# A change to a kernel

A Trainium2 kernel in raw Bass. Each change is traced through the code before it is run; then its result is given, and at the end why.

## The inputs

From the reference program:

~~~python
D_MODEL = 1024
BATCH = 1
SEQ = 512
DEPTH = 1
MEM_LEN = 256
HEAD_DIM = 64
ATTN_WIDTH = D_MODEL // 2
N_Q_HEADS = ATTN_WIDTH // HEAD_DIM
N_KV_HEADS = N_Q_HEADS // 4
Q_PER_KV = N_Q_HEADS // N_KV_HEADS
WINDOW = 128
BLOCK = 128
CONV_CH = D_MODEL // 4
CONV_WIDTH = 31
MEM_WIDTH = D_MODEL // 4
N_MEM_HEADS = MEM_WIDTH // HEAD_DIM
MIX_WIDTH = ATTN_WIDTH + CONV_CH + MEM_WIDTH
ROPE_THETA = 500000.0
ROPE_DIM = HEAD_DIM // 4
D_FF = 256 * math.ceil(8 * D_MODEL / 3 / 256)
EPS = 1e-6
Q_COLS = N_Q_HEADS * HEAD_DIM
KV_COLS = N_KV_HEADS * HEAD_DIM
GLU_COLS = 2 * CONV_CH
MQ_COLS = N_MEM_HEADS * HEAD_DIM
IN_COLS = Q_COLS + 2 * KV_COLS + GLU_COLS + MQ_COLS
SPLITS = [Q_COLS, Q_COLS + KV_COLS, Q_COLS + 2 * KV_COLS, Q_COLS + 2 * KV_COLS + GLU_COLS]
DEPTH_2 = 2
N_MIXERS = 2
N_HEADS = 16
N_KV_HEADS_2 = 4
GROUP = N_HEADS // N_KV_HEADS_2
IDX_HEADS = 8
IDX_DIM = 64
TOPK_MAX = 256
Q_BLOCK = 128
ROPE_THETA_2 = 10000.0
CONV_WIDTH_2 = 3
NORM_EPS = 1e-6
def setup_inputs(seed=0):
    out = dict(first_inputs(seed))
    for name, value in second_inputs(seed + 1).items():
        if name != "x":
            out[name + "_2"] = value
    return out
def setup_inputs(seed=0):
    import zlib
    import numpy as np
    out = dict(_drawn_inputs(seed))
    spreads = {}
    factors = {'g_q': 7.972,
     'g_k': 7.877,
     'sinks': 64.0,
     'b_dw': 3.859,
     'g_conv_ln': 2.918,
     'b_conv_ln': 8.0,
     'g_mem': 8.0,
     'g_mq': 8.0,
     'g_mk': 8.0,
     'norm1_g_2': 4.602,
     'norm2_g_2': 7.299,
     'attn_q_norm_g_2': 8.0,
     'attn_k_norm_g_2': 8.0,
     'idx_k_ln_g_2': 8.0,
     'idx_k_ln_b_2': 8.0}
    for name, (base, spread) in spreads.items():
        noise = np.random.default_rng([zlib.crc32(name.encode()), seed]).standard_normal(out[name].shape)
        drawn = base * np.exp(spread * noise) if base else spread * noise
        out[name] = __import__('jax').numpy.asarray(drawn.astype(out[name].dtype))
    for name, factor in factors.items():
        out[name] = (out[name] * factor).astype(out[name].dtype)
    return out
~~~

## The kernel

This version passes the check below. Parts that the changes do not touch are left out, as marked.

~~~python
import math
from contextlib import ExitStack
import concourse.bass as bass
from concourse import mybir
P = 128
T = 512
NT = T // P
D = 1024
KD = D // P
F = 2816
NF = F // P
EPS = 1e-6
# ... lines 13 to 22 left out
HD = 64
NEG = -1e30
TAPS = 31
# ... lines 26 to 50 left out
class Event:
    def __init__(self):
        self.tokens = None
        self.parked = []
# ... lines 55 to 82 left out
    def _push(self, t, gen, rank, need=None):
# ... lines 84 to 135 left out
        self.rank, self.n, self.after, self.fns, self.time, self.token = rank, n, after, fns, time, token
# ... lines 137 to 151 left out
    def add(self, after, fn, n=0, signal=True):
        fns = fn if isinstance(fn, list) else [fn]
        token = Token(self.sem) if signal else None
        self.tasks.n += 1
        self.pending.append(Item(self.tasks.rank, self.tasks.n, after, fns, self.fixed + self.per * n, token))
        return token
# ... lines 158 to 198 left out
    def __init__(self, tasks, items, after=()):
# ... lines 200 to 202 left out
    def take(self):
        e = Event()
        self.asked.append(e)
        self._serve()
        yield e
        return e.item, e.tokens
    def give(self, item, *tokens):
        self.free.append((item, list(tokens)))
        self._serve()
# ... lines 212 to 219 left out
class Acc:
    def __init__(self, bank, total, width):
        self.bank, self.total, self.width = bank, total, width
        self.n, self.done = 0, Event()
class Banks:
    def __init__(self, tasks, ps):
        self.tasks, self.ps = tasks, ps
# ... lines 227 to 230 left out
    def take(self, n=1):
        e = Event()
        self.asked.append((e, n))
        self._serve()
        yield e
        return e.item
    def _serve(self):
        while self.asked:
# ... lines 239 to 242 left out
            def cost(i):
                ts = [x.t for x in tokens_of(self.done[i:i + n])]
                t = 1e9 if None in ts else max(ts, default=0.0)
# ... lines 246 to 253 left out
    def give(self, b, *tokens):
        for j in range(b.i, b.i + b.n):
            self.held[j] = False
            self.done[j] = list(tokens)
        self._serve()
class Unit:
    def __init__(self, key, src, width, lo):
        self.key, self.src, self.width, self.lo = key, src, width, lo
class Stream:
# ... lines 263 to 268 left out
    def load(self, between):
        k = self.k
        for i, u in enumerate(self.units):
# ... lines 272 to 276 left out
            t = k.sp.dma(free, k.s_raw[s], k.counts, k.raw[:, s, :u.width], u.src, 4 * P * u.width)
            k.tasks.set(self.landed[i], t)
    def split(self):
        k = self.k
        for i, u in enumerate(self.units):
            if u.lo == "ada":
                continue
            w, free = yield from self.slots.take()
            yield self.landed[i]
            phase = PHASE.get(u.key[0], "ffn")
            k.tasks.rank = RANK["w_" + phase]
            raw = k.raw[:, i % NRAW, :u.width]
            hi, lo = k.whi[:, w, :u.width], k.wlo[:, w, :u.width]
            t_hi = k.act.add([self.landed[i], free], lambda e, hi=hi, raw=raw: e.activation(hi, raw, ACT.Copy), u.width)
            k.tasks.go(self.split_lo, i, u, w, raw, hi, lo, t_hi, free, rank=RANK["lo_" + phase])
    def split_lo(self, i, u, w, raw, hi, lo, t_hi, free):
# ... lines 293 to 295 left out
        t_lo = k.soonest([t_hi, self.landed[i], free], (k.dve, fn, u.width), (k.pool, fn, u.width))
# ... lines 297 to 310 left out
class Kernel:
# ... lines 312 to 362 left out
        self.banks = Banks(self.tasks, ctx.enter_context(nc.psum_tensor("ps", [P, 4096], F32)))
# ... lines 364 to 375 left out
    def soonest(self, after, *choices):
        q, fns, n = min(choices, key=lambda c: c[0].backlog(self.tasks.rank) + len(c[1]) * (c[0].fixed + c[0].per * c[2]))
        return [q.add(after, fn, n) for fn in fns]
    def add(self, after, out, a, b):
        fn = [lambda e: e.tensor_tensor(out, a, b, ALU.add)]
        n = out.free_size()
        return self.soonest(after, (self.dve, fn, n), (self.pool, fn, n))
    def weigh(self, after, p, by):
        n = p.shape[2]
        m = p.shape[1]
        return self.soonest(
            after,
            (self.pool, [lambda e: e.tensor_tensor(p, p, by.unsqueeze(2).to_broadcast([P, m, n]), ALU.mult)], 0.8 * m * n),
            (self.act, [lambda e, i=i: e.activation(p[:, i], p[:, i], ACT.Copy, scale=by[:, i:i + 1]) for i in range(m)], n),
# ... lines 390 to 393 left out
        def o(name, shape, dt=F32):
            size = 4
            for n in shape[1:]:
                size *= n
            t = self.sb(name, shape, dt, at=state[0])
            state[0] += (size + 31) // 32 * 32
            assert state[0] <= END, (name, state[0])
            return t
# ... lines 402 to 409 left out
    def load_row(self, r, src, after=()):
        e = self.row_tok[r] = Event()
        need = [self.row_free[r], list(after)]
        self.row_free[r] = []
        def load():
            yield need
            t = self.sp.dma(need, self.s_row[r], self.counts, self.row[r][:, :], src.partition_broadcast(P), 4 * P * D)
            self.tasks.set(e, t)
        self.tasks.go(load)
    def load_mod(self, r, l, cc, after=()):
# ... lines 420 to 426 stand in the diff
            fns.append(lambda e, a=a, b=b, st=st, sp=sp: e.matmul(out, a, b, start=st, stop=sp))
        return self.pe.add([list(after), [p[2] for p in pairs]], fns, n, last or signal)
# ... lines 429 to 431 left out
    def split(self, hi, lo, src, after):
        n = hi.free_size()
        t_hi = self.act.add(after, lambda e: e.activation(hi, src, ACT.Copy), n)
        yield t_hi
        t_lo = self.dve.add([after, t_hi], lambda e: e.tensor_tensor(lo, src, hi.bitcast(F32), ALU.subtract), n)
        return [t_hi, t_lo]
# ... lines 438 to 446 left out
    def half(self, tt, c, ps, tok, scale, shift, old, read):
        cs = slice(512 * c, 512 * c + 512)
# ... lines 449 to 473 left out
    def first_squares(self, tt):
        hold = self.hold[tt]
        yield self.x_tok[tt], hold
        for c in range(2):
            cs = slice(512 * c, 512 * c + 512)
# ... lines 479 to 482 left out
    def norm(self, tt, shift):
# ... lines 484 to 488 left out
        parts, reads, fronts = ([Event(), Event()] for _ in range(3))
        self.tasks.set(self.xt[tt], parts)
# ... lines 491 to 498 left out
        need = [t, hold, sq, x_tok]
        for half in range(2):
            self.tasks.go(self.norm_half, tt, half, shift, hold.item, need, parts[half], reads[half], fronts[half])
        yield reads
        self.xn.give(hold.item, reads)
    def norm_half(self, tt, half, shift, xn, need, done, read, front):
        cs = slice(512 * half, 512 * half + 512)
        cols = slice(tt * P, tt * P + P)
        k4 = slice(4 * half, 4 * half + 4)
# ... lines 508 to 517 left out
        bank = yield from self.banks.take()
# ... lines 519 to 522 left out
        src = bank.ap.rearrange("p (k t) -> p k t", k=4)
        s = yield from self.split(self.xh[:, k4, cols], self.xl[:, k4, cols], src, [t_t])
# ... lines 525 to 531 left out
    def give(self, bank, read):
        yield read
        self.banks.give(bank, read)
    def fm(self, groups, halves, on_done):
# ... lines 536 to 538 left out
        for t0, t1 in spans:
            cols = slice(t0 * P, t1 * P)
            xt = self.xt[t0:t1]
            for g, keys in enumerate(groups):
# ... lines 543 to 545 left out
                for kh, key in enumerate(keys):
# ... lines 547 to 549 left out
                    for j in range(2):
                        out = banks[g].ap[:, T * j + t0 * P:T * j + t1 * P]
                        for k in range(4):
                            kd = 4 * kh + k
                            c = slice(256 * k + P * j, 256 * k + P * j + P)
                            ends[j] = end = self.mm(
# ... lines 556 to 569 left out
    def tok_proj(self, groups, lhs, unit, scale, shift, started=None):
# ... lines 571 to 575 left out
        def product(kk, tt, c, signal):
            ready = self.w.ready[unit(kk)]
            ah, al, split = lhs(kk)
            cols = slice(tt * P, tt * P + P)
            wc = slice(512 * c, 512 * c + 512)
            yield [ready, split]
            _, wh, wl = ready.item
            return self.mm(
                banks[tt].ap[:, wc],
                [(ah[:, cols], wh[:, wc], [split, ready]),
# ... lines 586 to 601 left out
        for tt in range(NT):
# ... lines 603 to 614 left out
    def out_proj(self, name, y, scale, shift):
        old = self.new_norms()
        for c in range(2):
            for tt in range(NT):
                cols = slice(tt * P, tt * P + P)
# ... lines 620 to 623 left out
                for kk in range(KD):
# ... lines 625 to 627 left out
                    wc = slice(512 * (kk % 2), 512 * (kk % 2) + 512)
                    tok = self.mm(
# ... lines 630 to 644 left out
    def down(self, name, groups, h, scale, shift):
        split = {f: Event() for ks in groups for f in ks}
# ... lines 647 to 654 left out
        def split_h(g, free):
            for f in groups[g]:
# ... lines 657 to 659 left out
                toks = yield from self.split(hi, lo, self.ht[:, f, :], [h[f], free])
                self.tasks.set(split[f], toks)
        def started(g, tok):
            self.tasks.set(done[g], tok)
        def run(end):
            for g in range(1, len(groups)):
                self.tasks.go(split_h, g, [end] if g < 3 else [done[g - 2]], rank=RANK["split_h"])
            yield from self.tok_proj(groups, lambda f: home(f) + (split[f],), lambda f: (name, "d", f),
                                     scale, shift, started)
        return split, split_h, run
    def ffn(self, name, scale, shift, during=None, extra=None, kept={}):
        m0 = self.mark()
# ... lines 672 to 676 left out
        split, split_h, run = self.down(name, groups, h, scale, shift)
        self.tasks.go(split_h, 0, m0, rank=RANK["split_h"])
        own = Event()
        def borrow():
# ... lines 681 to 684 left out
            yield [split[f] for f in range(16, NF)]
            for b in bufs:
                self.xn.give(b[0], [split[f] for f in range(16, NF)])
# ... lines 688 to 717 left out
    def angles(self):
# ... lines 719 to 766 left out
        self.tasks.set(self.t_angles, t)
    def ada_setup(self):
# ... lines 769 to 774 left out
        self.t_angles = Event()
# ... lines 776 to 784 left out
    def ada_begin(self, l):
        m = self.mark()
        t_init = Event()
        self.ada_free = {"acc": [[m], [m]], "init": [t_init], "sum": [m], "gain": [m]}
# ... lines 789 to 794 left out
    def ada_step(self, key, raw, landed):
        _, l, cc, kd = key
        acc = self.ada_acc[cc % 2][:, :]
        cs = self.sm("c", kd)
        fr = self.ada_free
        if kd == 0:
# ... lines 801 to 807 left out
            yield t_b, self.t_c, fr["acc"][cc % 2]
            t = self.dve.add([landed, t_b, self.t_c, fr["acc"][cc % 2]], lambda e: e.scalar_tensor_tensor(
                acc, raw, cs, self.ada_init[:, :], ALU.mult, ALU.add), D)
            fr["init"] = [t]
        else:
            t = self.dve.add([landed, self.ada_t], lambda e: e.scalar_tensor_tensor(
                acc, raw, cs, acc, ALU.mult, ALU.add), D)
        self.ada_t = t
        if kd == KD - 1:
            self.tasks.go(self.ada_row, l, cc, t, acc)
        return t
    def ada_row(self, l, cc, t, acc):
        fr, s = self.ada_free, self.ada_sum
        e = Event()
        need, fr["sum"], fr["acc"][cc % 2] = fr["sum"], [e], [e]
        yield t, need
        t = self.pool.add([t, need], lambda e: e.partition_all_reduce(s[:, :], acc, P, RADD), 3130)
# ... lines 825 to 833 left out
    def head_norm(self, src, n, y, ms, tok, free, between=None):
        s3 = src.rearrange("p (h d) -> p h d", d=HD)
        y3 = y.rearrange("p (h d) -> p h d", d=HD)
        t = self.act.add([tok, free], lambda e: e.activation(y, src, ACT.Square, scale=HD ** -0.5), n * HD)
# ... lines 838 to 841 left out
        t = self.dve.add([t], lambda e: e.tensor_reduce(ms, y3, AX_X, ALU.add), n * HD)
# ... lines 843 to 845 left out
        t = self.dve.add([t, extra], lambda e: e.tensor_tensor(
            y3, s3, ms.unsqueeze(2).to_broadcast([P, n, HD]), ALU.mult), n * HD)
        return t
    def twice(self, buf, after):
        a, b = buf[:, :, 0, :], buf[:, :, 1, :]
        n = buf.shape[1] * HD
        return self.soonest(
            after,
            (self.dve, [lambda e: e.tensor_copy(b, a)], n / 2),
            (self.act, [lambda e: e.activation(b, a, ACT.Copy)], n),
        )
    def stacked(self, buf, heads, t, dst, free, lo=None):
        bank = yield from self.banks.take()
# ... lines 859 to 862 left out
        src = bank.ap[:, :n * P].rearrange("p (h t) -> p h t", t=P)
        t_hi = self.act.add([t_t, free], lambda e: e.activation(dst, src, ACT.Copy), n * P)
        yield t_hi
        if lo is None:
            t_lo = self.dve.add([t_t, t_hi], lambda e: e.tensor_tensor(
                dst[HD:P], src[HD:P], dst[HD:P].bitcast(F32), ALU.subtract), n * P)
        else:
            t_lo = self.dve.add([t_t, t_hi, free], lambda e: e.tensor_tensor(
                lo, src, dst.bitcast(F32), ALU.subtract), n * P)
        self.banks.give(bank, t_hi, t_lo)
        return [t_hi, t_lo], t_t
    def token_proj(self, tt, keys, rows, width, last, xh=None, xl=None, need=None):
        xh = self.xh if xh is None else xh
        xl = self.xl if xl is None else xl
        need = self.xt[tt] if need is None else need
        bank = yield from self.banks.take()
        cols = slice(tt * P, tt * P + P)
        tok = None
        for i, key in enumerate(keys):
# ... lines 882 to 884 left out
            for r in range(rows):
# ... lines 886 to 888 left out
                c = slice(width * r, width * r + width)
                end = r == rows - 1 or kd == KD - 1
                tok = self.mm(
                    bank.ap[:, :width],
# ... lines 893 to 896 left out
                )
            if last:
# ... lines 899 to 918 stand in the diff
        o, _ = yield from outs.take()
        bank = yield from self.banks.take()
        acc = acc_ev.item = Acc(bank, total, width)
        self.tasks.set(acc_ev)
        yield acc.done, free
        src = bank.ap[:, :width].rearrange("p (k t) -> p k t", k=hi.shape[1])
        s = yield from self.split(hi, lo, src, [acc.done, free])
        self.banks.give(bank, s)
        outs.give(o)
        for y in ys:
            self.tasks.set(y, s)
# ... lines 930 to 937 stand in the diff
        self.mem_buf = [None, None]
        self.mem_zero = Event()
        self.sq_ev = [Event(), Event()]
        for m in range(2):
# ... lines 942 to 949 stand in the diff
        buf, free = yield from self.xn.take()
        mx = buf[:, :]
# ... lines 952 to 966 left out
        cols = slice(m * P, m * P + P)
        toks = []
        for half in range(2):
            bank = yield from self.banks.take()
            k4 = slice(4 * half, 4 * half + 4)
            t = self.transposes(bank, [mx[:, k * P:k * P + P] for k in range(4 * half, 4 * half + 4)], [t4])
            yield t
            src = bank.ap.rearrange("p (k t) -> p k t", k=4)
            s = yield from self.split(self.memh[:, k4, cols], self.meml[:, k4, cols], src, [t, self.sq_ev])
            self.banks.give(bank, s)
            toks += s
        self.mem_buf[m] = (buf, t)
        self.tasks.set(self.mem_ev[m], toks)
    def mem_proj(self):
        for m in range(2):
            bank, tok = yield from self.token_proj(m, [("mem", i) for i in range(4)], 2, 512, m == 1,
                                                   self.memh, self.meml, self.mem_ev[m])
# ... lines 984 to 990 stand in the diff
        buf = xn[:, 256:768].rearrange("p (h a d) -> p h a d", h=4, a=2)
# ... lines 992 to 998 stand in the diff
        t = yield from self.head_norm(bank.ap[:, 0:256], 4, y, ms, tok, free, split_v)
        self.banks.give(bank, t, mv_ev[m])
        yield t
        t = self.pool.add([t, free], lambda e: e.tensor_tensor(
            buf[:, :, 0, :], y3, self.sm("gmk").unsqueeze(1).to_broadcast([P, 4, HD]), ALU.mult), 256)
        yield t
        t = self.twice(buf, [t])
        cols = slice(m * P, m * P + P)
        toks, t_t = yield from self.stacked(buf, range(4), t, mkh[:, :, cols], self.t_angles, mkl[:, :, cols])
        self.xn.give(xn, t_t)
        self.tasks.set(mk_ev[m], toks)
    def mix_tables(self, v):
        add = self.pool.add
        t0 = [self.t_angles, self.t_small, v["m0"]]
        yield t0
        for name, g, scale in (("q", "gq", HD ** -0.5), ("k", "gk", 1.0)):
# ... lines 1015 to 1018 left out
            for h in range(2):
                a, b = slice(8 * h, 8 * h + 8), slice(8 - 8 * h, 16 - 8 * h)
# ... lines 1021 to 1026 left out
        t = add(t0, lambda e: e.tensor_scalar(self.sm("gmq"), self.sm("gmq"), HD ** -0.5, None, ALU.mult), 100)
        t = add([t], lambda e: e.tensor_scalar(v["nsink"][:, :], self.sm("sinks"), -1.0, None, ALU.mult), 8)
        self.tasks.set(v["tab"], t)
    def rope16(self, v, tt, y, buf, n, name, after):
        C, S = v["C" + name], v["S" + name]
        out, tmp = buf[:, :, 0, :], buf[:, :, 1, :]
        y3 = y.rearrange("p (h d) -> p h d", d=HD)
        add = self.pool.add
        t = [add(after, lambda e: e.tensor_tensor(
            out, y3, C[:, tt, :].unsqueeze(1).to_broadcast([P, n, HD]), ALU.mult), n * HD)]
        for h in range(2):
            a, b = slice(8 * h, 8 * h + 8), slice(8 - 8 * h, 16 - 8 * h)
# ... lines 1039 to 1041 left out
    def mix(self):
        io, banks, tasks = self.io, self.banks, self.tasks
        pool, act, dve = self.pool, self.act, self.dve
        m0 = [self.mark(), [self.mod_tok[0, cc] for cc in range(6)]]
# ... lines 1046 to 1048 left out
        at_y = o.state[0]
        Y = Slots(tasks, [o(f"mixy{i}", [P, T]) for i in range(2)], m0)
# ... lines 1051 to 1058 stand in the diff
        v["Sq"], v["Sk"] = (o(n, [P, NT, 16]) for n in ("mixSq", "mixSk"))
        nsink = v["nsink"] = o("nsink", [P, 8])
        st = o("mixst", [P, 160])
# ... lines 1062 to 1068 stand in the diff
        z = self.sb("mixz", [P, NT, 256], F32, at=at_y)
        qs0 = self.sb("mixqs0", [P, 8, P], F32R, at=self.region + 4096)
        assert o.state[0] <= self.at_mem
        tz, t_mask = Event(), Event()
# ... lines 1073 to 1079 stand in the diff
                t = pool.add([t], lambda e, i=i, step=step, base=base, mult=mult: e.affine_select(
                    mask[:, i, :], mask[:, i, :], [[step, 256]], ALU.is_ge, NEG, base=base, channel_multiplier=mult), 100)
# ... lines 1082 to 1110 left out
        def on_u(g, bk, toks):
            first[g] = (bk, toks)
# ... lines 1113 to 1116 left out
        def conv(row_read):
            part = {}
            CT = Slots(tasks, [self.row["A"][:, 0:T], self.row["A"][:, T:2 * T]], row_read)
            def taps(j, q, acc, some, done):
                need = [t_h[j], tz, m1]
                for i in some:
                    yield need
                    yield q
                    src, wc = hp[:, j, i:i + T], self.sm("wdw", TAPS * j + i)
                    if i == some[0]:
                        add = self.sm("bdw", j) if i == 0 else 0.0
                        t = q.add(need, lambda e, src=src, wc=wc, add=add: e.tensor_scalar(
                            acc, src, wc, add, ALU.mult, ALU.add), T / 2)
                    elif q is dve:
                        t = q.add(need, lambda e, src=src, wc=wc: e.scalar_tensor_tensor(
                            acc, src, wc, acc, ALU.mult, ALU.add), 1.1 * T)
                    else:
                        tmp, fr = yield from CT.take()
                        t = self.soonest(
                            [t_h[j], tz, m1, fr],
                            (pool, [lambda e, src=src, wc=wc, tmp=tmp: e.tensor_scalar(tmp, src, wc, None, ALU.mult)], T / 2),
                            (act, [lambda e, src=src, wc=wc, tmp=tmp: e.activation(tmp, src, ACT.Copy, scale=wc)], T))
                        yield t
                        t = q.add([need, t], lambda e, tmp=tmp: e.tensor_tensor(acc, acc, tmp, ALU.add), T)
# ... lines 1141 to 1143 left out
            for j in range(2):
                for q, acc, some in ((dve, cacc[:, j, :], range(0, SPLIT)), (pool, cacc2[:, j, :], range(SPLIT, TAPS))):
                    part[j, q] = Event()
                    tasks.go(taps, j, q, acc, some, part[j, q], rank=RANK["taps"])
# ... lines 1148 to 1156 left out
            def normed(tt):
# ... lines 1158 to 1160 left out
                src = bank.ap[:, 0:256]
                s6, mv = st[:, 8 * tt:8 * tt + 6], st[:, 32 + 2 * tt:34 + 2 * tt]
                t = dve.add([t, m1], lambda e: e.bn_stats(s6, src), 256)
                t = dve.add([t], lambda e: e.bn_aggr(mv, s6), 30)
                yield t
                t = self.rstd(mv[:, 1:2], [t])
                yield t
                t = dve.add([t, [b[1] for b in ybuf]], lambda e: e.tensor_scalar(
                    z[:, tt, :], src, mv[:, 0:1], mv[:, 1:2], ALU.subtract, ALU.mult), 256)
# ... lines 1170 to 1174 left out
            for j in range(2):
# ... lines 1176 to 1182 left out
                toks = yield from self.split(self.xh[:, 4 + j, :], self.xl[:, 4 + j, :], ysil[:, j, :], [t, q_end])
                for tt in range(NT):
                    tasks.set(y_tok[4 + j, tt], toks)
        k_ev, v_ev, mq_ev, q_ev = ([Event() for _ in range(NT)] for _ in range(4))
        def kv_post(tt, bank, tok):
            y, fy = yield from Y.take()
# ... lines 1189 to 1195 stand in the diff
            t = yield from self.head_norm(bank.ap, 8, y[:, :], ms, tok, fy, split_v)
            banks.give(bank, t, v_ev[tt])
# ... lines 1198 to 1200 left out
            y3 = y[:, 256:512].rearrange("p (h d) -> p h d", d=HD)
            t_m = pool.add([t, fq, v["tab"]], lambda e: e.tensor_tensor(
                buf[:, 2:6, 0, :], y3, self.sm("gmq").unsqueeze(1).to_broadcast([P, 4, HD]), ALU.mult), 256)
# ... lines 1204 to 1206 left out
            cols = slice(tt * P, tt * P + P)
            toks, _ = yield from self.stacked(buf, [0, 1], t, kh2[:, :, cols], m0, kl2[:, :, cols])
            tasks.set(k_ev[tt], toks)
            toks, t_t = yield from self.stacked(buf, [2, 3, 4, 5], t, mqs[:, :, cols], m1)
            QR.give(buf, t_t)
            tasks.set(mq_ev[tt], toks)
        QS = Slots(tasks, [qs0, qs1], m0)
        def q_post(tt, bank, tok):
# ... lines 1215 to 1226 left out
            toks = []
            for half in range(2):
                h4 = slice(4 * half, 4 * half + 4)
                s, t_t = yield from self.stacked(buf, range(4 * half, 4 * half + 4), t, qs[:, h4, :], fs)
                toks += s
            QR.give(buf, t_t)
            q_ev[tt].item = qs
            tasks.set(q_ev[tt], toks)
        SP = [Slots(tasks, [(S[g], PB[g])], m1) for g in range(2)]
        MP = Slots(tasks, [(PM[i], st[:, 132 + 4 * i:134 + 4 * i], st[:, 134 + 4 * i:136 + 4 * i]) for i in range(2)], m1)
        pts = Slots(tasks, PT, m1)
        s_ev = Event()
        def sinks():
            yield m1, v["tab"]
            ts = [pool.add([m1, v["tab"]], lambda e, g=g: e.tensor_copy(
                S[g][:, :, 256:257], nsink[:, 4 * g:4 * g + 4].unsqueeze(2)), 4) for g in range(2)]
            tasks.set(s_ev, ts)
# ... lines 1244 to 1246 left out
        def window(tt, g):
            keys = slice(0, 256) if tt == 0 else slice((tt - 1) * P, (tt + 1) * P)
# ... lines 1249 to 1254 left out
            for pair in range(2):
                bank = yield from banks.take()
                for i in range(2):
                    h = 4 * g + 2 * pair + i
                    tok = self.mm(bank.ap[:, 256 * i:256 * i + 256],
# ... lines 1260 to 1276 left out
            t_p = self.weigh([t], pb[:, :, 0:256], sm)
            yield t_p, acc_ev[tt]
# ... lines 1279 to 1289 stand in the diff
            yield [sc_ev[tt, g] for g in range(2)]
            QS.give(q_ev[tt].item, [sc_ev[tt, g] for g in range(2)])
        def mem_att(pp, h):
            pr, side = h // 2, h % 2
            cols = slice(2 * pp * P, 2 * pp * P + 2 * P)
            (pb, nm, sm), fr = yield from MP.take()
            mq = mq_ev[2 * pp:2 * pp + 2]
            yield mk_ev, mq
            bank = yield from banks.take()
            for i in range(2):
                c = slice((2 * pp + i) * P, (2 * pp + i + 1) * P)
                tok = self.mm(bank.ap[:, 256 * i:256 * i + 256],
                              [(mqs[:, h, c], mkh[:, h, :], []), (mqs[:, h, c], mkl[:, h, :], [])],
                              True, True, [bank.free, mk_ev, mq])
# ... lines 1304 to 1313 left out
            yield t
            t_p = self.weigh([t], pb[:, :, :], sm)
# ... lines 1316 to 1324 stand in the diff
            MP.give((pb, nm, sm), read)
        yield from self.fm([[("u", g, kh) for kh in range(2)] for g in range(2)], True, on_u)
# ... lines 1327 to 1329 left out
        for tt in range(NT):
            bank, tok = yield from self.token_proj(tt, [("kvm", i) for i in range(4)], 2, 512, tt == NT - 1)
            tasks.go(kv_post, tt, bank, tok, rank=RANK["kv1"])
        def memory(pp):
            two = (2 * pp, 2 * pp + 1)
            cols = slice(two[0] * P, two[1] * P + P)
            for pr in range(2):
                acc_ev["m", pp, pr] = Event()
                tasks.go(self.attended, acc_ev["m", pp, pr], mouts, 4, 256, self.xh[:, 6 + pr:7 + pr, cols],
                         self.xl[:, 6 + pr:7 + pr, cols], [q_end[tt] for tt in two], [y_tok[6 + pr, tt] for tt in two], rank=RANK["out"])
                for h in (2 * pr, 2 * pr + 1):
# ... lines 1341 to 1343 left out
        for tt in range(NT):
# ... lines 1345 to 1347 left out
            cols = slice(tt * P, tt * P + P)
# ... lines 1349 to 1362 left out
    def dsa_tables(self, v):
        add = self.pool.add
# ... lines 1365 to 1367 left out
        for name, g, scale in (("q", "gq2", HD ** -0.5), ("k", "gk2", 1.0)):
            C, S = v["C" + name], v["S" + name]
            gb = self.sm(g).unsqueeze(1)
            t = add([v["m0"]], lambda e, g=g, scale=scale: e.tensor_scalar(
                self.sm(g), self.sm(g), scale, None, ALU.mult), 100)
            for h in range(2):
                a, b = slice(32 * h, 32 * h + 32), slice(32 - 32 * h, 64 - 32 * h)
                out.append(add([t, v["m0"]], lambda e, C=C, gb=gb, a=a: e.tensor_tensor(
                    C[:, :, a], cos, gb[:, :, a].to_broadcast([P, NT, 32]), ALU.mult), P))
                t1 = add([t, v["m0"]], lambda e, S=S, gb=gb, a=a, b=b: e.tensor_tensor(
                    S[:, :, a], sin, gb[:, :, b].to_broadcast([P, NT, 32]), ALU.mult), P)
# ... lines 1379 to 1383 left out
    def rope64(self, y, buf, n, C, S, after):
        add = self.pool.add
        y3 = y.rearrange("p (h d) -> p h d", d=HD)
        ts = [add(after, lambda e: e.tensor_tensor(
            buf[:, :, 0, :], y3, C.unsqueeze(1).to_broadcast([P, n, HD]), ALU.mult), n * HD)]
        for h in range(2):
            a, b = slice(32 * h, 32 * h + 32), slice(32 - 32 * h, 64 - 32 * h)
            ts.append(add(after, lambda e, a=a, b=b: e.tensor_tensor(
                buf[:, :, 1, a], y3[:, :, b], S[:, a].unsqueeze(1).to_broadcast([P, n, 32]), ALU.mult), n * 32))
        return add(ts, lambda e: e.tensor_tensor(buf[:, :, 0, :], buf[:, :, 0, :], buf[:, :, 1, :], ALU.add), n * HD)
    def rope_plain(self, q, src, out, tt, after):
        n = out.shape[1]
        s3 = src.rearrange("p (h d) -> p h d", d=HD)
        cb = self.cs2[:, 0, tt, :].unsqueeze(1).to_broadcast([P, n, 32])
        sb = self.cs2[:, 1, tt, :].unsqueeze(1).to_broadcast([P, n, 32])
        ts = []
        for h in range(2):
            a, b = slice(32 * h, 32 * h + 32), slice(32 - 32 * h, 64 - 32 * h)
            ts.append(q.add(after, lambda e, a=a: e.tensor_tensor(out[:, :, 0, a], s3[:, :, a], cb, ALU.mult), n * 32))
            ts.append(q.add(after, lambda e, a=a, b=b: e.tensor_tensor(
                out[:, :, 1, a], s3[:, :, b], sb, ALU.mult), n * 32))
        yield ts
        t = [self.pool.add(ts, lambda e, a=a, op=op: e.tensor_tensor(
            out[:, :, 0, a], out[:, :, 0, a], out[:, :, 1, a], op), n * 32)
            for a, op in ((slice(0, 32), ALU.subtract), (slice(32, 64), ALU.add))]
        yield t
        return ts, self.twice(out, t)
    def dsa(self):
        banks, tasks = self.banks, self.tasks
        pool, act, dve = self.pool, self.act, self.dve
        m0 = [self.mark(), self.front, [self.mod_tok[1, cc] for cc in range(6)]]
        v = {"m0": m0, "tab": Event()}
        o = self.region_alloc(self.region)
# ... lines 1417 to 1423 stand in the diff
            v[n] = o("dsa" + n, [P, NT, HD])
        st = o("dsast", [P, 160])
        wi = st[:, 128:160]
        Y = Slots(tasks, [(y, st[:, 88 + 8 * i:96 + 8 * i]) for i, y in enumerate(y_bufs)], m0)
        qs0 = o("dsaqs0", [P, 8, T], F32R)
# ... lines 1429 to 1435 stand in the diff
        REL = Slots(tasks, [ou(f"dsarel{i}", [P, T]) for i in range(2)], m0)
# ... lines 1437 to 1444 stand in the diff
                base[:, 384:512], base[:, 384:512], [[-1, P]], ALU.is_ge, NEG, base=0, channel_multiplier=1), P)
            tasks.set(t_base, t)
# ... lines 1447 to 1459 left out
        def idx_key(tt, bank, tok, read):
            src = bank.ap[:, 256:320]
            s6, mv = st[:, 8 * tt:8 * tt + 6], st[:, 32 + 2 * tt:34 + 2 * tt]
            yield tok, m0
            t = dve.add([tok, m0], lambda e: e.bn_stats(s6, src), 64)
# ... lines 1465 to 1468 left out
            t = dve.add([t], lambda e: e.bn_aggr(mv, s6), 8)
            yield t
            t_r = self.rstd(mv[:, 1:2], [t])
# ... lines 1472 to 1474 left out
            t = dve.add([t, t_r, fy], lambda e: e.tensor_scalar(
                yk, src, mv[:, 0:1], mv[:, 1:2], ALU.subtract, ALU.mult), 64)
# ... lines 1477 to 1482 left out
            cols = slice(tt * P, tt * P + P)
            toks, t_t = yield from self.stacked(kr, [0], t, kih[:, :, cols], m0, kil[:, :, cols])
            Y.give((y, ms), t_t)
            tasks.set(ki_ev[tt], toks)
# ... lines 1487 to 1505 left out
        def index(tt):
# ... lines 1507 to 1511 left out
            def head(h, before, done):
                rel, fr = yield from REL.take()
                bank = yield from banks.take()
                tok = self.mm(bank.ap[:, :n], [(qi[:, h, :], kih[:, 0, :n], []), (qi[:, h, :], kil[:, 0, :n], [])],
# ... lines 1516 to 1548 left out
        k_ev, v_ev = ([Event() for _ in range(NT)] for _ in range(2))
        def kv_post(tt, bank, tok):
# ... lines 1551 to 1557 stand in the diff
            t = yield from self.head_norm(bank.ap[:, 0:256], 4, y[:, 0:256], ms[:, 0:4], tok, [fy, m0], split_v)
            banks.give(bank, t, v_ev[tt])
# ... lines 1560 to 1566 left out
            cols = slice(tt * P, tt * P + P)
            toks, t_t = yield from self.stacked(buf, range(4), t, kh2[:, :, cols], m0, kl2[:, :, cols])
            QR.give(buf, t_t)
            tasks.set(k_ev[tt], toks)
        q_ev = {(c, tt): Event() for c in range(2) for tt in range(NT)}
        q_end = [Event() for _ in range(NT)]
        def q_post(c, tt, bank, tok):
# ... lines 1574 to 1583 left out
            if c == 0:
                dst, free = qs0[:, :, tt * P:tt * P + P], m1
            else:
                dst, free = yield from QS.take()
            toks = []
            for half in range(2):
                s, t_t = yield from self.stacked(buf, range(4 * half, 4 * half + 4), t, dst[:, 4 * half:4 * half + 4, :], free)
                toks += s
            QR.give(buf, t_t)
            q_ev[c, tt].item = dst
            tasks.set(q_ev[c, tt], toks)
        SP = Slots(tasks, [(PB[i], st[:, 104 + 8 * i:108 + 8 * i], st[:, 108 + 8 * i:112 + 8 * i]) for i in range(3)], idx_ev)
        pts = Slots(tasks, PT, idx_ev)
        outs = Slots(tasks, range(2))
        y_tok = {(kk, tt): Event() for kk in range(KD) for tt in range(NT)}
        def heads(tt, g, acc_ev, read_q):
            n = P * (tt + 1)
            c, g2 = g // 2, g % 2
# ... lines 1602 to 1609 left out
            for i0 in range(0, 4, per):
                bank = yield from banks.take()
                for i in range(per):
                    hq = 4 * g2 + i0 + i
                    tok = self.mm(bank.ap[:, w * i:w * i + max(n, 256)],
# ... lines 1615 to 1629 left out
            yield t
            t_p = self.weigh([t], pb[:, :, :n], sm)
# ... lines 1632 to 1642 stand in the diff
            yield read
            QS.give(q_ev[1, tt].item, read)
        def attention(tt):
            cols = slice(tt * P, tt * P + P)
            for c in range(2):
                acc_ev = Event()
                k4 = slice(4 * c, 4 * c + 4)
# ... lines 1650 to 1652 left out
                for g2 in range(2):
                    tasks.go(heads, tt, 2 * c + g2, acc_ev, read[g2], rank=RANK["heads"] + tt / 10)
                if c:
                    tasks.go(free_q, tt, read)
        for tt in range(NT):
# ... lines 1658 to 1666 left out
        for tt in range(1, NT):
# ... lines 1668 to 1672 left out
        for tt in range(NT):
# ... lines 1674 to 1693 left out
    def conv_mixer(self):
        act, dve, banks, tasks = self.act, self.dve, self.banks, self.tasks
        m0 = [self.mark(), [self.mod_tok[1, cc] for cc in range(6)]]
# ... lines 1697 to 1701 left out
        ZC = Slots(tasks, [o(f"zc{i}", [P, T]) for i in range(4)], m0)
        c_ev, z_ev, h = ([Event() for _ in range(KD)] for _ in range(3))
        groups = [[0, 1], [2, 3, 4], [5, 6, 7]]
        split, split_h, run = self.down("cv", groups, h, "G", True)
        tasks.go(split_h, 0, m0, rank=RANK["split_h"])
        def c_gate(f, ps, tok, done):
            cs, fr = yield from CS.take()
            yield tok
            t = act.add([tok, fr], lambda e: e.activation(cs[:, :], ps, ACT.Copy), T)
# ... lines 1711 to 1713 left out
        def conv(f, ps, tok, done):
# ... lines 1715 to 1721 left out
            acc, fc = yield from ZC.take()
            yield t
            t = dve.add([t, fc], lambda e: e.tensor_scalar(acc[:, :], z[:, 0:T], w3[0], None, ALU.mult), T // 2)
            for r in (1, 2):
                yield t
                t = dve.add([t], lambda e, r=r: e.scalar_tensor_tensor(
                    acc[:, :], z[:, r:r + T], w3[r], acc[:, :], ALU.mult, ALU.add), T)
            ZP.give(z, t)
            z_ev[f].item = acc
            tasks.set(z_ev[f], t)
        def b_gate(f, ps, tok, done):
            yield tok, z_ev[f]
            acc = z_ev[f].item
            t = dve.add([tok, z_ev[f], m0], lambda e: e.tensor_tensor(self.ht[:, f, :], ps, acc[:, :], ALU.mult), T)
            ZC.give(acc, t)
# ... lines 1737 to 1812 left out
def build(nc, io):
    with ExitStack() as ctx:
# ... lines 1815 to 1831 left out
        def rows(*which):
            def load():
                for r, src in which:
                    if isinstance(src, tuple):
                        k.load_mod(r, *src)
                    else:
                        k.load_row(r, src)
# ... lines 1839 to 1852 left out
        k.tasks.go(k.w.split)
        for tt in range(NT):
# ... lines 1855 to 1862 left out
def kernel(**inputs):
# ... lines 1864 to 1870 left out
    def give(name, a):
        a = _np.ascontiguousarray(a)
        arrays[f"in_{name}_dram"] = a
        io[name] = nc.dram_tensor(f"in_{name}_dram", a.shape, _mybir.dt.from_np(a.dtype), kind="ExternalInput").ap()
# ... lines 1875 to 1903 left out
    a = _np.zeros((9, 128, 328), w.dtype)
# ... lines 1905 to 1931 left out
~~~

## The check

Each version is built for the chip and then run in the instruction-level simulator with its race detector on. The run must end, and the outputs must be finite and agree with the reference within bounds. A version can fail by a data race, a semaphore race, a deadlock, NaN or inf, wrong values, a read of memory that it has not written, or a refusal by the build. The simulator fills memory that was never written with NaN and refuses most reads of bytes that still belong to an earlier tile. The race detector takes semaphore waits and drains, with what follows from them, as order. Queue order serves between TensorE's matmuls and transposes, except in the row-tile case below; on another engine it does not order a compute instruction's write after an earlier compute instruction's read, whatever the distance. It also counts as data races, when nothing orders them, two engines on one PSUM bank and 32-partition quadrant, reads included; two matmuls from different row tiles of one tiling mode into one bank and quadrant; and two Pool instructions in which different Q7 cores both read or both write the same 16 partitions, the cores being counted from each operand's start partition. A wait on an engine's compute instruction covers its earlier compute instructions. Most reads of SBUF or PSUM bytes last written under another tensor's name are refused, padding included.

## Change 1, to the kernel above

~~~diff
--- before.py
+++ after.py
@@ -420,7 +420,7 @@
         self.load_row(r, self.mods[6 * l + cc], [self.mod_tok[l, cc], list(after)])
     def mm(self, out, pairs, first, last, after, signal=False):
         n = out.shape[-1]
-        n = (n if n >= 256 else 4 * n) * len(pairs)
+        n = (n if n >= 256 and pairs[0][0].dtype == F32R else 4 * n) * len(pairs)
         fns = []
         for i, (a, b, _) in enumerate(pairs):
             st, sp = first and i == 0, last and i == len(pairs) - 1
@@ -899,20 +899,27 @@
                 self.w.release(key, tok)
             yield self.pe
         return bank, tok
+    def out_of(self, dst, src, after):
+        n = src.free_size()
+        return self.soonest(
+            after,
+            (self.act, [lambda e: e.activation(dst, src, ACT.Copy)], n),
+            (self.dve, [lambda e: e.tensor_copy(dst, src)], n),
+        )
     def attend(self, tiles, t_p, pts, acc, parts, need, read):
-        (ph, pl), fp = yield from pts.take()
+        pt, fp = yield from pts.take()
         bank = yield from self.banks.take()
         t = self.transposes(bank, tiles, [t_p])
         self.tasks.set(read, t)
         yield t, fp
-        s = yield from self.split(ph[:, :], pl[:, :], bank.ap, [t, fp])
+        s = self.out_of(pt[:, :], bank.ap, [t, fp])
         self.banks.give(bank, s)
         yield s, need
-        for vh, vl, c in parts:
+        for vs, c in parts:
             acc.n += 1
-            tok = self.mm(acc.bank.ap[:, :acc.width], [(vh, ph[:, c], [s, need]), (vl, ph[:, c], []), (vh, pl[:, c], [])],
+            tok = self.mm(acc.bank.ap[:, :acc.width], [(vs, pt[:, c], [s, need])],
                           acc.n == 1, acc.n == acc.total, [acc.bank.free], signal=True)
-        pts.give((ph, pl), tok)
+        pts.give(pt, tok)
         if acc.n == acc.total:
             self.tasks.set(acc.done, tok)
     def attended(self, acc_ev, outs, total, width, hi, lo, free, ys):
@@ -930,8 +937,8 @@
     def mem_setup(self):
         o = self.region_alloc(self.at_mem)
         mkh, mkl = (o(n, [P, 4, 256], F32R) for n in ("mkh", "mkl"))
-        mvh, mvl = (o(n, [P, 2, 2, 3, HD], F32R) for n in ("mvh", "mvl"))
-        self.mem_kv = (mkh, mkl, mvh, mvl, [Event(), Event()], [Event(), Event()])
+        mv = o("mv", [P, 2, 2, 3, HD])
+        self.mem_kv = (mkh, mkl, mv, [Event(), Event()], [Event(), Event()])
         self.memh, self.meml = (self.sb(n, [P, KD, 256], F32R, at=self.at_ht + (8 + 4 * i) * 4 * T)
                                 for i, n in enumerate(("memh", "meml")))
         self.mem_ev = [Event(), Event()]
@@ -942,8 +949,8 @@
             self.tasks.go(self.mem_norm, m, rank=RANK["memory"])
         def zero():
             yield self.t_angles
-            t = [self.pool.add([self.t_angles], lambda e, a=a: e.memset(
-                a[:, :, :, 1, :].rearrange("p a b d -> p (a b) d").bitcast(F32), 0.0), 128) for a in (mvh, mvl)]
+            t = self.pool.add([self.t_angles], lambda e: e.memset(
+                mv[:, :, :, 1, :].rearrange("p a b d -> p (a b) d"), 0.0), 128)
             self.tasks.set(self.mem_zero, t)
         self.tasks.go(zero)
     def mem_norm(self, m):
@@ -984,7 +991,7 @@
             self.tasks.go(self.mem_post, m, bank, tok, rank=RANK["memory"])
         self.tasks.set(self.mem_read, tok)
     def mem_post(self, m, bank, tok):
-        mkh, mkl, mvh, mvl, mk_ev, mv_ev = self.mem_kv
+        mkh, mkl, mv, mk_ev, mv_ev = self.mem_kv
         xn, free = self.mem_buf[m]
         y = xn[:, 0:256]
         y3 = y.rearrange("p (h d) -> p h d", d=HD)
@@ -992,7 +999,8 @@
         ms = self.mstat[:, 2 + 4 * m:6 + 4 * m]
         vsrc = bank.ap[:, 256:512].rearrange("p (a b d) -> p a b d", a=2, b=2)
         def split_v():
-            toks = yield from self.split(mvh[:, m, :, 0:3:2, :], mvl[:, m, :, 0:3:2, :], vsrc, [tok, self.t_angles])
+            toks = self.out_of(mv[:, m, :, 0:3:2, :], vsrc, [tok, self.t_angles])
+            yield toks
             self.tasks.set(mv_ev[m], toks, self.mem_zero)
             return toks
         yield tok, free, self.t_angles
@@ -1051,8 +1059,8 @@
         QR = Slots(tasks, [o(f"mixqr{i}", [P, 8, 2, HD]) for i in range(2)], m0)
         qs1 = o("mixqs1", [P, 8, P], F32R)
         kh2, kl2 = (o(n, [P, 2, T], F32R) for n in ("mixkh", "mixkl"))
-        vzh, vzl = (o(n, [P, NT, 3, HD], F32R) for n in ("mixvh", "mixvl"))
-        mkh, mkl, mvh, mvl, mk_ev, mv_ev = self.mem_kv
+        vz = o("mixv", [P, NT, 3, HD])
+        mkh, mkl, mv, mk_ev, mv_ev = self.mem_kv
         mask = o("mixmask", [P, 2, 256])
         v = {"m0": m0, "tab": Event()}
         v["Cq"], v["Ck"] = (o(n, [P, NT, HD]) for n in ("mixCq", "mixCk"))
@@ -1062,7 +1070,7 @@
         mqs = o("mqs", [P, 4, T], F32R)
         S = [o(f"mixS{g}", [P, 4, 260]) for g in range(2)]
         PB = [o(f"mixP{g}", [P, 4, 260]) for g in range(2)]
-        PT = [(o(f"mixpth{i}", [P, T], F32R), o(f"mixptl{i}", [P, T], F32R)) for i in range(2)]
+        PT = [o(f"mixpt{i}", [P, T]) for i in range(4)]
         cacc2 = o("cacc2", [P, 2, T])
         PM = [o(f"mixM{i}", [P, 2, 256]) for i in range(2)]
         ysil = self.sb("ysil", [P, 2, T], F32, at=self.region + 8192)
@@ -1073,7 +1081,7 @@
         def constants():
             yield m0
             ts = [pool.add([m0], lambda e: e.memset(hp[:, :, 0:30], 0.0), 30)]
-            ts += [pool.add([m0], lambda e, a=a: e.memset(a[:, :, 1, :].bitcast(F32), 0.0), 128) for a in (vzh, vzl)]
+            ts.append(pool.add([m0], lambda e: e.memset(vz[:, :, 1, :], 0.0), 128))
             tasks.set(tz, ts)
             t = pool.add([m0], lambda e: e.memset(mask[:, :, :], 0.0), 256)
             for i, step, base, mult in ((0, -1, 0, 1), (1, -1, P, 1), (1, 1, -1, -1)):
@@ -1189,7 +1197,8 @@
             ms = st[:, 40 + 8 * tt:48 + 8 * tt]
             vsrc = bank.ap[:, P:2 * P].rearrange("p (g d) -> p g d", d=HD)
             def split_v():
-                toks = yield from self.split(vzh[:, tt, 0:3:2, :], vzl[:, tt, 0:3:2, :], vsrc, [tok, m0])
+                toks = self.out_of(vz[:, tt, 0:3:2, :], vsrc, [tok, m0])
+                yield toks
                 tasks.set(v_ev[tt], toks, tz)
                 return toks
             yield tok
@@ -1279,11 +1288,10 @@
             acc, read = acc_ev[tt].item, []
             for j in ((0,) if tt == 0 else (0, 1)):
                 blk = j if tt == 0 else tt - 1 + j
-                vh = vzh[:, blk, g:g + 2, :].rearrange("p a d -> p (a d)")
-                vl = vzl[:, blk, g:g + 2, :].rearrange("p a d -> p (a d)")
+                vs = vz[:, blk, g:g + 2, :].rearrange("p a d -> p (a d)")
                 read.append(Event())
                 tasks.go(self.attend, [pb[:, h, j * P:j * P + P] for h in range(4)], t_p, pts, acc,
-                         [(vh, vl, slice(0, T))], v_ev[blk], read[-1])
+                         [(vs, slice(0, T))], v_ev[blk], read[-1])
             yield read
             SP[g].give((sb, pb), read)
         def free_qs(tt):
@@ -1316,9 +1324,8 @@
             yield t_p, acc_ev["m", pp, pr]
             read, parts = Event(), []
             for blk in range(2):
-                vh = mvh[:, blk, pr, side:side + 2, :].rearrange("p a d -> p (a d)")
-                vl = mvl[:, blk, pr, side:side + 2, :].rearrange("p a d -> p (a d)")
-                parts.append((vh, vl, slice(256 * blk, 256 * blk + 256)))
+                vs = mv[:, blk, pr, side:side + 2, :].rearrange("p a d -> p (a d)")
+                parts.append((vs, slice(256 * blk, 256 * blk + 256)))
             tasks.go(self.attend, [pb[:, i, blk * P:blk * P + P] for blk in range(2) for i in range(2)], t_p, pts,
                      acc_ev["m", pp, pr].item, parts, mv_ev, read)
             yield read
@@ -1417,7 +1424,7 @@
         y_bufs = [o(f"dsay{i}", [P, T]) for i in range(2)]
         QR = Slots(tasks, [o(f"dsaqr{i}", [P, 8, 2, HD]) for i in range(2)], m0)
         kh2, kl2 = (o(n, [P, 4, T], F32R) for n in ("dsakh", "dsakl"))
-        vzh, vzl = (o(n, [P, NT, 2, 3, HD], F32R) for n in ("dsavh", "dsavl"))
+        vz = o("dsav", [P, NT, 2, 3, HD])
         base = o("dsabase", [P, T])
         score = [None] + [o(f"score{tt}", [P, P * (tt + 1)]) for tt in range(1, NT)]
         for n in ("Cq", "Sq", "Ck", "Sk"):
@@ -1429,7 +1436,7 @@
         QS = Slots(tasks, [o(f"dsaqs1{i}", [P, 8, P], F32R) for i in range(2)], m0)
         u0 = o.state[0]
         PB = [o(f"dsaP{i}", [P, 4, T]) for i in range(3)]
-        PT = [(o(f"dsapth{i}", [P, T], F32R), o(f"dsaptl{i}", [P, T], F32R)) for i in range(2)]
+        PT = [o(f"dsapt{i}", [P, T]) for i in range(4)]
         ou = self.region_alloc(u0)
         kih, kil = (ou(n, [P, 1, T], F32R) for n in ("dsakih", "dsakil"))
         QI = Slots(tasks, [ou(f"dsaqis{i}", [P, 8, P], F32R) for i in range(2)], m0)
@@ -1437,8 +1444,7 @@
         tz, t_base = Event(), Event()
         def constants():
             yield m0
-            ts = [pool.add([m0], lambda e, a=a: e.memset(
-                a[:, :, :, 1, :].rearrange("p a b d -> p (a b) d").bitcast(F32), 0.0), 256) for a in (vzh, vzl)]
+            ts = pool.add([m0], lambda e: e.memset(vz[:, :, :, 1, :].rearrange("p a b d -> p (a b) d"), 0.0), 256)
             tasks.set(tz, ts)
             t = pool.add([m0], lambda e: e.memset(base[:, :], 0.0), 256)
             t = pool.add([t], lambda e: e.affine_select(
@@ -1551,7 +1557,8 @@
             (y, ms), fy = yield from Y.take()
             vsrc = bank.ap[:, 256:512].rearrange("p (a b d) -> p a b d", a=2, b=2)
             def split_v():
-                toks = yield from self.split(vzh[:, tt, :, 0:3:2, :], vzl[:, tt, :, 0:3:2, :], vsrc, [tok, m0])
+                toks = self.out_of(vz[:, tt, :, 0:3:2, :], vsrc, [tok, m0])
+                yield toks
                 tasks.set(v_ev[tt], toks, tz)
                 return toks
             yield tok, m0
@@ -1632,11 +1639,10 @@
             yield t_p, acc_ev
             read = []
             for j in range(tt + 1):
-                vh = vzh[:, j, c, g2:g2 + 2, :].rearrange("p a d -> p (a d)")
-                vl = vzl[:, j, c, g2:g2 + 2, :].rearrange("p a d -> p (a d)")
+                vs = vz[:, j, c, g2:g2 + 2, :].rearrange("p a d -> p (a d)")
                 read.append(Event())
                 tasks.go(self.attend, [pb[:, h, j * P:j * P + P] for h in range(4)], t_p, pts, acc_ev.item,
-                         [(vh, vl, slice(0, T))], v_ev[j], read[-1])
+                         [(vs, slice(0, T))], v_ev[j], read[-1])
             yield read
             SP.give((pb, nm, sm), read)
         def free_q(tt, read):
~~~

### Trace

1. Hunks in order.
- `mm`: the cost figure `n` now also depends on `pairs[0][0].dtype`.
- New `out_of(dst, src, after)`: one copy on ACT or DVE through `soonest`. `attend`: one fp32 `pt` in place of `ph, pl`, and one product in place of three.
- `mem_setup`, `zero`: `mv` replaces `mvh, mvl`; one memset of the middle 64 columns.
- `mem_post`: new unpacking of `mem_kv`; `split_v` calls `out_of` on columns 256:512 of the projection's bank.
- `mix`: `vz` replaces `vzh, vzl`; `PT` becomes four fp32 tiles; one memset; `split_v` in `kv_post` calls `out_of`.
- `window`, `mem_att`: parts become pairs `(vs, c)`.
- `dsa`: `vz`, `PT`, memset, `split_v` and `heads` in the same way.

2. `mm` line. For fp32 operands at n=512 the figure is 4*512*1 = 2048, against 512*3 = 1536 for the three F32R products. It goes only into `self.pe.add(..., fns, n, ...)` as a time estimate, and `fns` comes from the loop over pairs. Order in the build may move; the arithmetic does not. Closed.

3. Operands of the new product. `vs` is `vz[:, blk, g:g + 2, :]`, two adjacent groups of 64, so 128 stationary columns; `pt[:, c]` is 512 or 256 moving columns. Both are fp32 in SBUF, and the output is one bank of 512 fp32 words. The Trainium skill's TensorE page allows a moving operand of 128×512 for all dtypes. In the memory case block 0 takes columns 0:256 and block 1 256:512, both accumulating into `acc.bank.ap[:, :256]`. `acc.n == 1` starts the group as before. Legal.

4. Does every element of `vs` have a writer under its new name? Groups 0 and 2 come from `0:3:2`; group 1 comes from the memset. `v_ev[tt]` is set with `toks, tz`, and `mv_ev[m]` with `toks, self.mem_zero`. The product waits `[s, need]`. For g=0 the read covers groups 0,1; for g=1 groups 1,2. In `dsa`, index c is 0 or 1 and `g2` 0 or 1, the same covering. No unwritten byte.

5. Space. `mv` is 2*2*3*64*4 = 3072 bytes against 6144 for the old pair. `vz` in `mix` is 4*3*64*4 = 3072 against 6144; in `dsa` it is 6144 against 12288. `PT` is 4*2048 = 8192, the same as two pairs of 2048+2048. Everything after shrinks downward; `at_y`, `region + 4096` and `region + 8192` are fixed starts, and the tiles declared before `vz` keep their addresses. In `dsa`, `u0` moves down, but `PB`, `PT` and the `ou` tiles all start from it, and `SP` and `pts` still begin with `idx_ev`. Closed.

6. Can four slots of `pts` deadlock on banks? `attend` takes `pt`, then a bank, waits for `t, fp`, queues the copy and gives the bank before `yield s, need`. The wait for V is thus made without the transpose bank. The accumulator's bank is already held, since the callers yield `acc_ev` first. No cycle appears. On `attend`'s own bank there is one writer, PE, and one reader whose `after` is `[t, fp]`; the next owner gets `s`. The slot is returned with `tok`. Ordered.

7. `split_v` as a generator: `out_of` returns a list from `soonest`, and `yield toks` keeps the function a generator with its return value. `tensor_copy` and `activation` each read PSUM and write fp32 SBUF. VectorE and ScalarE may both read PSUM. Legal on either engine.

8. Who else reads the bank at that time? `head_norm` starts with
`t = self.act.add([tok, free], lambda e: e.activation(y, src, ACT.Square, scale=HD ** -0.5), n * HD)`
where `src` is `bank.ap[:, 0:256]` (memory, `dsa`) or `bank.ap` (`mix`). That ACT read waits only for the projection `tok` and the y buffer. `between` is `split_v`.
Old order: `split` queued `t_hi` on ACT, behind the Square, and `t_lo` on DVE with `[after, t_hi]`. A wait on ACT's `t_hi` covers its earlier instructions, so DVE entered the bank only after both ACT reads.
New order: if `soonest` picks DVE, the copy has `after = [tok, m0]` or `[tok, self.t_angles]`. Neither names the Square. The wait through `t_hi` has gone with the removed split.

9. Does something else order DVE behind that Square? The next printed DVE instruction is `t = self.dve.add([t], ... tensor_reduce(ms, y3 ...))`, which waits for the Square. Lines 838 to 841, where `between` would be run, stand before it and are left out. `split_v` captures only `tok`, so whichever line calls it passes no Square token. A `yield t` there would hold the Python task until the item is placed; semaphore waits come from `after`. The final multiply waits `[t, extra]`, which orders it after the copy, not the copy after the Square. If the call came after the reduction, DVE would be covered, but the multiply follows closely at 846 and the four missing lines sit before the reduction.

10. Is DVE chosen in practice? `soonest` compares `backlog + fixed + per * n`. Take `kv_post` for tt=0: ACT has just received a 512-wide Square and must also do 128 for the copy, while the DVE choice is a 128-wide copy. In `mem_post` and the `dsa` version it is a 256-wide Square and a 256-wide copy. There are 2 + 4 + 4 = 10 calls: tt=0, a middle tt=2 and the last tt=3 all build the same pair of reads. The backlogs cannot be computed from the printed lines, yet ten picks all falling on ACT, right after ACT was loaded, is unlikely.

11. Consequence. Square on ACT over partitions 0 to 127 and the DVE copy over the same partitions of the same bank can start together once `tok` arrives. Disjoint columns, 0:256 against 256:512, do not help: the Trainium skill's PSUM page says two engines on the same bank and quadrant collide, reads against reads included. If ACT is picked, both reads sit on one engine and the later DVE multiply waits for `extra`, so that branch is clean.

12. Weighing. Values, shapes, zero columns, space and slots hold. The unordered pair of PSUM reads in `split_v` is the fault met first, dependent on `soonest` choosing DVE at least once and on the unseen position of `between`. The forecast is a PSUM bank conflict between the ACT Square and the DVE copy, reported as a data race.

Verdict before the run: it fails with a data race (chance of passing: 13 in 100).

### Result

The version failed with a data race.

~~~text
PsumBankConflict: PSUM bank conflict (core 0): Activation READ(ps) and the earlier DVE READ(ps) both use PSUM bank 0, partitions 0-31, and nothing orders them: the earlier instruction is DVE instruction #92 and engine Activation is only synchronized with DVE instructions through #90.
Prior Instruction I-14804 : DVE TensorCopy wait:S[s_pe]>=48 out=[dt.float32@mv_79_set:[[768, 128], [192, 2], [128, 2], [1, 64]]] in=[dt.float32@ps_set+256:[[4096, 128], [1, 256]]]  update:S[s_dve]++1
Current Instruction I-12406 : ACT Activation wait:S[s_pe]>=48 out=[dt.float32@xn1_70_set:[[1024, 128], [1, 256]]] in=[dt.float32@ps_set:[[4096, 128], [1, 256]], 0, 0.125, 0] func=ActivationFunctionType.Square  update:S[s_act]++1
~~~

## Trying a fix

Step 8 found it. I-14804 is the DVE copy into `mv` from `ps` columns 256:512; I-12406 is the ACT Square of columns 0:256. Both wait only for `s_pe>=48`, in bank 0. The copies belong on ACT in all three `split_v`.

~~~diff
--- before.py
+++ after.py
@@ -1000,5 +1000,5 @@
         vsrc = bank.ap[:, 256:512].rearrange("p (a b d) -> p a b d", a=2, b=2)
         def split_v():
-            toks = self.out_of(mv[:, m, :, 0:3:2, :], vsrc, [tok, self.t_angles])
+            toks = [self.act.add([tok, self.t_angles], lambda e: e.activation(mv[:, m, :, 0:3:2, :], vsrc, ACT.Copy), 256)]
             yield toks
             self.tasks.set(mv_ev[m], toks, self.mem_zero)
@@ -1198,5 +1198,5 @@
             vsrc = bank.ap[:, P:2 * P].rearrange("p (g d) -> p g d", d=HD)
             def split_v():
-                toks = self.out_of(vz[:, tt, 0:3:2, :], vsrc, [tok, m0])
+                toks = [self.act.add([tok, m0], lambda e: e.activation(vz[:, tt, 0:3:2, :], vsrc, ACT.Copy), P)]
                 yield toks
                 tasks.set(v_ev[tt], toks, tz)
@@ -1558,5 +1558,5 @@
             vsrc = bank.ap[:, 256:512].rearrange("p (a b d) -> p a b d", a=2, b=2)
             def split_v():
-                toks = self.out_of(vz[:, tt, :, 0:3:2, :], vsrc, [tok, m0])
+                toks = [self.act.add([tok, m0], lambda e: e.activation(vz[:, tt, :, 0:3:2, :], vsrc, ACT.Copy), 256)]
                 yield toks
                 tasks.set(v_ev[tt], toks, tz)
~~~

Square and copy now share ACT, and the DVE multiply waits `[t, extra]`, where `extra` likely holds the tokens that `split_v` returns. The bank is given back with `v_ev` or `mv_ev` included. `attend` keeps its free choice, since its copy is the only reader of that bank. The risks are a left-out line that makes `extra` something else, and a fault in the four `PT` slots or in the order of an accumulation, hidden so far. Neither looks likely. Chance of passing: 80 in 100.

The patched version passed the check.

The run confirms that the patched version passes the check; it was not run on a chip. The patch cures the fault: the Square and the V copy both run on ACT in each of the three `split_v`. It gives up the free choice of engine there, and keeps the single fp32 copy and the choice in `attend`. That `extra` holds the copy's tokens was a guess at left-out lines. The two `kv_post` hunks were not tested alone.

## Why change 1 failed

The rule that decides the case is from the Trainium skill's PSUM page: accesses by two engines to one PSUM bank and quadrant, reads included, must be ordered. Before the change, `split` protected these lines: its DVE subtract waited `[after, t_hi]`, and `t_hi` was an ACT copy queued behind the Square.

A chip would be harmed if the reads overlap: that page measured such a pair, disjoint columns included, as `PSUM_COLLISION`, status 1004, mostly with wrong data.

The trace in hindsight. The forecast was right, by the real cause. Step 8 decided it, and step 11 supplied the bank rule.

Step 9 is false in "`split_v` captures only `tok`": the waits are `[tok, self.t_angles]` or `[tok, m0]`. Its conclusion stands, since neither names the Square. Step 8 is slightly off where it says that the Square waits only for `tok` and the y buffer: in the `dsa` version `free` is `[fy, m0]`. This changes nothing, since `m0` does not name the copy.

Step 9 rested on left-out lines for where `between` runs, steps 9 and 11 on them for `extra`, and step 10 guessed the pick. The failing run settles that DVE was picked at least once, in the memory projection. It shows no pick for either `kv_post`. The patched version's pass agrees with step 11 that the branch with both reads on ACT is clean.

To carry over. When a two-step split (ACT copy, then DVE subtract) of a PSUM bank becomes one copy on whichever engine is free, list the bank's other accesses in the same quadrants and check that each one on another engine is ordered before or after the copy, by waits and what follows from them, even at disjoint columns.
